# A change to a kernel

A Trainium2 kernel in Tile. Each change is traced through the code before it is run; then its result is given, and at the end why.

## The inputs

From the reference program:

~~~python
D_MODEL = 1024
BATCH = 1
SEQ = 1024
DEPTH = 1
HEAD_DIM = 64
N_MIXERS = 4
GROUP_W = D_MODEL // N_MIXERS
GROUP_HEADS = GROUP_W // HEAD_DIM
CONV_K = 31
GLA_DK = HEAD_DIM // 2
GLA_RANK = 16
GLA_TAU = 16.0
GLA_CHUNK = 64
DIL_PAIRS = ((128, 1), (512, 4), (2048, 16))
DIL_BLOCK = 128
ROPE_THETA = 10000.0
SGU_CHUNK = 128
D_FF = 2816
FFN_CONV_K = 3
EPS = 1e-6
NEG_INF = -1e30
IN_WIDTHS = (
    GROUP_W, GROUP_W,
    GROUP_HEADS * GLA_DK, GROUP_HEADS * GLA_DK,
    GROUP_W, GROUP_W, GLA_RANK,
    GROUP_W, GROUP_W, GROUP_W,
    GROUP_W, GROUP_W,
)
N_IN = sum(IN_WIDTHS)
kernel_name = 'hybrid_four_mixer_block'
_first_inputs = setup_inputs
_narrow_inputs = setup_inputs
~~~

The reference program's inputs, by name, type and shape:

~~~text
x: float32 [1, 1024, 1024]
c: float32 [1, 1024]
ada_w: float32 [1, 1024, 6144]
ada_b: float32 [1, 6144]
ln1_g: float32 [1, 1024]
w_in: float32 [1, 1024, 2576]
conv_w: float32 [1, 31, 256]
conv_b: float32 [1, 256]
cln_g: float32 [1, 256]
cln_b: float32 [1, 256]
gla_w2: float32 [1, 16, 128]
gla_b: float32 [1, 128]
gla_norm_g: float32 [1, 64]
sgu_ln_g: float32 [1, 256]
sgu_ln_b: float32 [1, 256]
sgu_w: float32 [1, 4, 128, 128]
sgu_b: float32 [1, 4, 128]
w_out: float32 [1, 1024, 1024]
ln2_g: float32 [1, 1024]
ffn_up: float32 [1, 1024, 5632]
ffn_conv_w: float32 [1, 3, 5632]
ffn_conv_b: float32 [1, 5632]
ffn_down: float32 [1, 2816, 1024]
lnf_g: float32 [1024]
~~~

## The kernel

This version passes the check below. Parts that the changes do not touch are left out, as marked.

~~~python
from contextlib import ExitStack, contextmanager, nullcontext
import concourse.bass as bass
from concourse import mybir
from concourse._compat import with_exitstack
from concourse.masks import make_identity
F32 = mybir.dt.float32
F32R = mybir.dt.float32r
I32 = mybir.dt.int32
AF = mybir.ActivationFunctionType
ALU = mybir.AluOpType
AX = mybir.AxisListType
P = 128
D = 1024
S = 1024
KT = D // P
NT = S // P
DFF = 2816
FT = DFF // P
CONV_K = 31
EPS = 1e-6
N_M = 15
N_K2 = 5
ADA_1 = ((0,), (1,), (2, 3), (4, 5), (6, 7))
C_AV, C_AG = 0, 256
C_BQ, C_BK, C_BV, C_BG = 512, 640, 768, 1024
C_CQ, C_CK, C_CV = 1296, 1552, 1808
C_DU, C_DV = 2064, 2320
FEAT_COLS = (C_AG + P, C_CQ, C_CK, C_CQ + P, C_CK + P, C_BQ, C_BK)
TOK_COLS = (C_DV, C_DU, C_CV, C_BV)
O_C, O_L1, O_L2, O_CG, O_CB, O_VB, O_GB, O_SB, O_AB = 0, 8, 16, 24, 26, 28, 30, 31, 35
O_CW = 83
O_FW = O_CW + 62
O_FB = O_FW + 132
N_COL = O_FB + 44
@with_exitstack
def trunk(ctx, tc, x, cols, ada_1, ada_2, ada_b, w_a, w_feat, w_tok, w_glr, gla_w2, gla_norm_g,
          sgu_ln_g, sgu_ln_b, sgu_wt, w_out, ffn_up, ffn_down, lnf_g,
          rope_cos, rope_sin, dil_mask, gla_mask, head_mask, out):
    nc = tc.nc
    ve, ac, gp, pe, sy = nc.vector, nc.scalar, nc.gpsimd, nc.tensor, nc.sync
    cst = ctx.enter_context(tc.tile_pool(name="cst", bufs=1))
    big = ctx.enter_context(tc.tile_pool(name="big", bufs=1))
    def t_h(dt=F32R):
        return big.tile([P, 512], dt, tag="h", name="h_t", bufs=32)
    def t_x(dt=F32):
        return big.tile([P, 1024], dt, tag="x1", name="x1_t", bufs=8)
    def t_wf():
        return big.tile([P, 1088], F32, tag="wf", name="wf_t", bufs=2)
    def t_wh():
        return big.tile([P, 1088], F32R, tag="wh", name="wh_t", bufs=4)
    def split(dst_h, dst_l, src, eng):
        ac.copy(dst_h, src)
        eng.tensor_tensor(dst_l, src, dst_h.bitcast(F32), op=ALU.subtract)
    def rsqrt(dst, ss, shape, scale, pool):
        v = pool.tile(shape, F32, tag="rs_v", name="rs_v", bufs=2)
        t = pool.tile(shape, F32, tag="rs_t", name="rs_t", bufs=2)
        ve.tensor_scalar(v, ss, scale, EPS, op0=ALU.mult, op1=ALU.add)
        ve.tensor_scalar(dst.bitcast(I32), v.bitcast(I32), -0.5, 1597463007.0, op0=ALU.mult, op1=ALU.add)
        for _ in range(3):
            ve.tensor_tensor(t, dst, dst, op=ALU.mult)
            ve.scalar_tensor_tensor(t, t, -0.5, v, op0=ALU.mult, op1=ALU.mult)
            ve.scalar_tensor_tensor(dst, t, 1.5, dst, op0=ALU.add, op1=ALU.mult)
    def load_split(src, n, eng=None):
        f = t_wf()
        sy.dma_start(f[:, :n], src)
        h, l = t_wh(), t_wh()
        split(h[:, :n], l[:, :n], f[:, :n], eng or gp)
        return h, l
    def mm3(ps, lh, ll, rh, rl, first, last):
        pe.matmul(ps, ll, rh, start=first, stop=False)
        pe.matmul(ps, lh, rl, start=False, stop=False)
        return pe.matmul(ps, lh, rh, start=False, stop=last)
    def half(g):
        return slice(g * 512, (g + 1) * 512)
    ms = cst.tile([P, NT], F32, name="ms")
    rr = cst.tile([P, NT], F32, name="rr")
    adab1 = cst.tile([P, 2, KT], F32, name="adab1")
    ident = cst.tile([P, P], F32, name="ident")
    make_identity(nc, ident)
    ones = cst.tile([P, P], F32, name="ones")
    gp.memset(ones, 1.0)
    col = cst.tile([P, 384], F32, name="col")
    sy.dma_start(col[:, :N_COL], cols)
    def cc(o, n=1):
        return col[:, o:o + n]
    cond = cst.tile([P, KT], F32, name="cond")
    dec = cst.tile([P, 16], F32, name="dec")
    mod = cst.tile([P, 5, KT], F32, name="mod")
    active = []
    def spawn(g):
        active.append(g)
    def step():
        for g in list(active):
            if next(g, 0) == 0:
                active.remove(g)
    def weave(main, *bgs):
        credit = [0.0] * len(bgs)
        for _ in main:
            for n, (g, rate) in enumerate(bgs):
                credit[n] += rate
                while credit[n] >= 1:
                    credit[n] -= 1
                    next(g, 0)
            step()
    def flush(*gens):
        for g in gens:
            for _ in g:
                step()
        while active:
            step()
    class Weights:
        def __init__(self, srcs):
            self.srcs, self.nd, self.f, self.ready, self.debt = srcs, 0, [], [], 0
        def dma(self):
            if self.nd < len(self.srcs):
                src, n = self.srcs[self.nd]
                f = t_wf()
                sy.dma_start(f[:, :n], src)
                self.f.append((f, n))
                self.nd += 1
        def split(self):
            if not self.f:
                self.dma()
            if self.f:
                f, n = self.f.pop(0)
                h, l = t_wh(), t_wh()
                split(h[:, :n], l[:, :n], f[:, :n], gp)
                self.ready.append((h, l))
                self.dma()
        def get(self):
            if not self.ready:
                self.split()
                self.debt += 1
            return self.ready.pop(0)
        def refill(self):
            yield 1
            if self.debt:
                self.debt -= 1
            else:
                self.split()
    ph1 = ExitStack()
    c1 = ph1.enter_context(tc.tile_pool(name="c1", bufs=1))
    sm1 = ph1.enter_context(tc.tile_pool(name="sm1", bufs=2))
    m1 = ph1.enter_context(tc.tile_pool(name="m1", bufs=1))
    ps1 = ph1.enter_context(tc.tile_pool(name="ps1", bufs=1, space=bass.MemoryType.PSUM))
    def t_m(dt=F32):
        return m1.tile([P, 1024], dt, tag="m", name="m_t", bufs=N_M)
    def p_s():
        return ps1.tile([P, 512], F32, tag="s", name="s_ps", bufs=8)
    def x_load(i):
        sy.dma_start(xt[i], x[i * P:(i + 1) * P, :])
    g1b = c1.tile([P, 1024], F32, name="g1b")
    xt = [t_x() for _ in range(NT)]
    ada_t = {}
    SQ = ((1, 2), (1, 3))
    PM = (4, 0, 0, 0, 0)
    def ada_load(p):
        ada_t[p] = []
        ts = ADA_1[p]
        for q in range(2 * len(ts)):
            f = (t_x() if ts[0] > 3 and q % 2 else t_m())
            sy.dma_start(f, ada_1[2 * ts[0] + q])
            ada_t[p].append(f.rearrange("p (k n) -> p k n", k=4 // len(ts)))
    def ada_block(p, k):
        nk = 4 // len(ADA_1[p])
        return ada_t[p][k // nk][:, k % nk, :]
    def ada_mac(p):
        acc = accs[p] = sm1.tile([P, 512], F32, tag="k2", name="acc1", bufs=N_K2)[:, :256 * len(ADA_1[p])]
        for k in range(PM[p], KT):
            if k == PM[p]:
                r = ve.tensor_scalar(acc, ada_block(p, k), cond[:, k:k + 1], None, op0=ALU.mult)
            else:
                r = ve.scalar_tensor_tensor(acc, ada_block(p, k), cond[:, k:k + 1], acc, op0=ALU.mult, op1=ALU.add)
        mac_last[:] = [r.ins]
    W1 = Weights([(w_a[k], 1024) for k in range(4)] + [(w_feat[FEAT_COLS.index(C_AG + P)], 1024)]
                 + [(w_feat[1], 1024), (w_feat[2], 1024), (w_tok[2, 0], 1024), (w_tok[2, 1], 1024), (w_feat[3], 1024), (w_feat[4], 1024)]
                 + [(w_glr[0], 1088), (w_glr[1], 1088), (w_tok[3, 0], 1024), (w_tok[3, 1], 1024), (w_feat[5], 1024), (w_feat[6], 1024)]
                 + [(w_tok[0, 0], 1024), (w_tok[0, 1], 1024), (w_tok[1, 0], 1024), (w_tok[1, 1], 1024)])
    for i in range(4):
        x_load(i)
    ada_load(0)
    W1.dma()
    ada_load(1)
    for i in range(4, 8):
        x_load(i)
    ada_load(2)
    ac.activation(cond, cc(O_C, 8), AF.Silu)
    ve.tensor_scalar(adab1[:, 0, :], cc(O_AB + 8, 8), 1.0, None, op0=ALU.add)
    ve.tensor_scalar(adab1[:, 1, :], cc(O_AB + 32, 8), 1.0, None, op0=ALU.add)
    def row_scale(tiles, g, outs, pool, on_ac=()):
        rsqrt(rr[:, 4 * g:4 * g + 4], ms[:, 4 * g:4 * g + 4], [P, 4], 1.0 / D, pool)
        for i in range(4):
            r = rr[:, 4 * g + i:4 * g + i + 1]
            if i in on_ac:
                ac.mul(outs[i], tiles[4 * g + i], r)
            else:
                scaled = ve.tensor_scalar(outs[i], tiles[4 * g + i], r, None, op0=ALU.mult)
        return scaled.ins
    @contextmanager
    def after(*ins):
        with ExitStack() as st:
            for i in ins:
                st.enter_context(tc.issue_after(i))
            yield
    def norm_T(rows, k, ps_tile):
        tp = ps_tile()
        for j in range(4):
            pe.transpose(tp[:, j * P:(j + 1) * P], rows[j][:, k * P:(k + 1) * P], ident)
        return tp
    xrT = [t_m() for _ in range(KT)]
    def norm1(g, behind=None):
        xr = xt[4 * g:4 * g + 4]
        for i in range(4):
            m = ms[:, 4 * g + i:4 * g + i + 1]
            if (g, i) in SQ:
                parts = sm1.tile([P, 2], F32, tag="sq2", name="sq2")
                junk = sm1.tile([P, 512], F32, tag="k2", name="junk", bufs=N_K2)
# ... lines 218 to 221 left out
            else:
                with tc.issue_after(behind) if behind else nullcontext():
                    ac.activation(g1b, xr[i], AF.Square, accum_out=m)
        return row_scale(xt, g, xr, sm1, (1, 3))
    def norm1_T(g, ks):
        for k in ks:
            tp = norm_T(xt[4 * g:4 * g + 4], k, p_s)
            (ve.tensor_copy if k in (3, 7) else ac.copy)(xrT[k][:, half(g)], tp)
    hH = [[None, None] for _ in range(KT)]
# ... lines 231 to 233 left out
    def ada_sum(p):
        for n in range(2 * len(ADA_1[p])):
            c = 2 * ADA_1[p][0] + n
            cs = slice(n * P, (n + 1) * P)
            ms_ = [(ada_block(p, k)[:, cs], cond[:, k:k + 1]) for k in range(PM[p])]
            if p in accs:
                ms_.append((accs[p][:, cs], ones[:, 0:1]))
            for i, (w, v) in enumerate(ms_):
                r = pe.matmul(sum_ps[:, c:c + 1], w, v, start=i == 0, stop=i == len(ms_) - 1)
        return r.ins
    def ada_mod(p):
        t0, n = ADA_1[p][0], len(ADA_1[p])
        tp, ks = sum_ps[:, 2 * t0:2 * (t0 + n)], slice(t0, t0 + n)
        ve.tensor_tensor(mod[:, 1, ks], tp[:, 0:n], cc(O_AB + t0, n), op=ALU.add)
        ve.tensor_tensor(mod[:, 0, ks], tp[:, n:2 * n], adab1[:, 0, ks], op=ALU.add)
        ve.tensor_tensor(mod[:, 0, ks], mod[:, 0, ks], cc(O_L1 + t0, n), op=ALU.mult)
    def modulate(ks, g):
        for k in ks:
            hf = xrT[k][:, half(g)]
            hH[k][g], hL[k][g] = t_h(), t_h()
            r = ac.activation(hH[k][g], hf, AF.Identity, bias=mod[:, 1, k:k + 1], scale=mod[:, 0, k:k + 1])
            if g:
                ve.tensor_scalar(hf, hf, mod[:, 0, k:k + 1], mod[:, 1, k:k + 1], op0=ALU.mult, op1=ALU.add)
            else:
                r = ac.activation(hf, hf, AF.Identity, bias=mod[:, 1, k:k + 1], scale=mod[:, 0, k:k + 1])
            gp.tensor_tensor(hL[k][g], hf, hH[k][g].bitcast(F32), op=ALU.subtract)
        return r
    def first(wk, ks, g):
        for k in ks:
            for n in range(3):
                for ft in range(4 - g):
                    cs = slice((k % 2) * 512 + ft * P, (k % 2) * 512 + (ft + 1) * P)
                    r = pe.matmul(a_ps[ft][g], wk[n == 1][:, cs], hL[k][g] if n == 2 else hH[k][g],
                                  start=k == 0 and n == 0, stop=k == KT - 1 and n == 2)
        return r.ins
    sum_ps = p_s()
    ve.memset(sum_ps, 0.0)
    scaled = norm1(0)
    norm1_T(0, range(2))
    with after(scaled):
        ada_mac(0)
        W1.split()
        with after(*mac_last):
            ada_mac(1)
    ada_sum(0)
    wk = W1.get()
    ada_mod(0)
    r0 = modulate(ADA_1[0], 0).ins
    a_ps = [[p_s(), None] for _ in range(4)]
    with after(ada_sum(1)):
# ... lines 284 to 289 left out
    for p in range(1, len(ADA_1)):
# ... lines 291 to 304 left out
        rounded = modulate(ks, 1)
        with tc.issue_after(rounded.ins):
            W1.split()
        if p + 1 < len(ADA_1):
            with after(*mac_last) if p > 1 else after(scaled):
                ada_mac(p + 1)
            ada_sum(p + 1)
        first(wk, ks, 1)
    W1.split()
    def proj_feat(done, halves=(0, 1)):
        wh, wl = W1.get()
# ... lines 316 to 369 left out
    def chain(*gens):
        for g in gens:
            yield from g
# ... lines 373 to 378 left out
    def gate(t, g, val, gt):
        ac.activation(hA[t][:, half(g)], gt, AF.Sigmoid)
        yield 1
        ve.tensor_tensor(hA[t][:, half(g)], val, hA[t][:, half(g)], op=ALU.mult)
# ... lines 383 to 397 left out
    def conv_norm():
        for g in range(2):
            mv = sm1.tile([P, 4, 2], F32, tag="mvD", name="mvA", bufs=2)
            rs = sm1.tile([P, 4], F32, tag="rsD", name="rsA", bufs=2)
            tk = t_m()
            for i in range(0, 4, 2):
# ... lines 404 to 410 left out
                for n in range(2):
                    st = sm1.tile([P, 6], F32, tag="bn", name="bn", bufs=2)
# ... lines 413 to 416 left out
            for i in range(4):
                tv = tk[:, i * 256:(i + 1) * 256]
                ve.tensor_scalar(tv, tv, mv[:, i, 0:1], rs[:, i:i + 1], op0=ALU.subtract, op1=ALU.mult)
            yield 1
            for t in range(2):
# ... lines 422 to 424 left out
                yield 1
                ac.activation(yA[t][:, half(g)], tp, AF.Identity, bias=cc(O_CB + t), scale=cc(O_CG + t))
    def silus():
        for t in range(2):
            ac.activation(yA[t], yA[t], AF.Silu)
            oT[t] = yA[t]
            have.update(((t, 0), (t, 1)))
        for i in range(2):
            ac.activation(sg[i], sg[i], AF.Silu)
            v3 = sg[i].rearrange("p (a e) -> p a e", e=64)
            gp.tensor_tensor(v3, v3, ngb.unsqueeze(1).broadcast_to([P, 16, 64]), op=ALU.mult)
            yield 1
        have.add("sg")
# ... lines 438 to 446 left out
    gp.affine_select(out=wT, in_=wT, pattern=[[0, 4], [1, P]], compare_op=ALU.is_ge, fill=0.0, base=0, channel_multiplier=-1)
    vD, uD = [], []
    def d_v(b, ps):
# ... lines 450 to 458 left out
        mv = sm1.tile([P, 4, 2], F32, tag="mvD", name="mvD", bufs=2)
        rs = sm1.tile([P, 4], F32, tag="rsD", name="rsD", bufs=2)
        for i in range(4):
            st = sm1.tile([P, 6], F32, tag="bn", name="bn", bufs=2)
# ... lines 463 to 465 left out
        for i in range(4):
            vv = v[:, i * 256:(i + 1) * 256]
            ve.tensor_scalar(vv, vv, mv[:, i, 0:1], rs[:, i:i + 1], op0=ALU.subtract, op1=ALU.mult)
        yield 1
        v3 = v.rearrange("p (i n) -> p i n", i=4)
        gp.tensor_tensor(v3, v3, lgb[:, 0:1, :].broadcast_to([P, 4, 256]), op=ALU.mult)
        gp.tensor_tensor(v3, v3, lgb[:, 1:2, :].broadcast_to([P, 4, 256]), op=ALU.add)
    def d_u(b, ps):
# ... lines 474 to 495 left out
        for n in range(2):
# ... lines 497 to 499 left out
            yield 1
            oH[6 + n][q], oL[6 + n][q] = t_h(), t_h()
            split(oH[6 + n][q], oL[6 + n][q], tp, ve)
    cosT, sinT = t_m(), t_m()
    sy.dma_start(cosT, rope_cos)
# ... lines 505 to 507 left out
    def rope(key):
        st = {}
        def done(g, ps):
            if g == 0:
                st["x"], st["y"] = t_m(), t_x()
            X, Y = st["x"], st["y"]
# ... lines 514 to 524 left out
            if key[1] == "0":
                qk[key] = t_m(F32R), t_x(F32R)
                split(*qk[key], Y, gp)
            else:
                qk[key] = Y
        return done
    def c_v(b, ps):
        if b == 0:
            vC.extend([t_m(), t_m()])
        yield 1
        ac.copy(vC[b // 2][:, half(b % 2)], ps)
    conv = conv_taps()
    def gate1(g, ps):
        return gate(1, g, a_ps[1][g], ps)
# ... lines 539 to 545 left out
    def attend(hp, qb):
# ... lines 547 to 552 left out
        mx = sm1.tile([P, 2, 3], F32, tag="mx", name="mx", bufs=4)
        den = mx[:, :, 2]
        scs, ss = [None, None], [None, None]
        def score(hl):
            r = slice(64 * hl, 64 * hl + 64)
            scs[hl] = []
            for c0, c1_ in chunks:
                sc = p_s()
                if hp == 0:
                    mm3(sc[:, :c1_ - c0], q_[0][r, qs], q_[1][r, qs], k_[0][r, c0:c1_], k_[1][r, c0:c1_], True, True)
                else:
                    pe.matmul(sc[:, :c1_ - c0], q_[r, qs], k_[r, c0:c1_], start=True, stop=True)
                scs[hl].append(sc)
        def masked(hl):
            s = ss[hl] = t_m()
            for m, (c0, c1_) in enumerate(chunks):
                mo = 896 - qb * P
                ve.tensor_tensor_reduce(s[:, c0:c1_], scs[hl][m][:, :c1_ - c0], maskT[:, mo + c0:mo + c1_], 1.0, -3e38,
                                        ALU.add, ALU.max, mx[:, hl, m:m + 1])
            if len(chunks) == 2:
                ve.tensor_tensor(mx[:, hl, 0:1], mx[:, hl, 0:1], mx[:, hl, 1:2], op=ALU.max)
            ve.tensor_scalar(mx[:, hl, 0:1], mx[:, hl, 0:1], -0.125, None, op0=ALU.mult)
        def expo(hl):
            s = ss[hl]
            ac.activation(s[:, :n], s[:, :n], AF.Exp, bias=mx[:, hl, 0:1], scale=0.125, accum_out=den[:, hl:hl + 1])
        def normed(hl):
            ve.reciprocal(den[:, hl:hl + 1], den[:, hl:hl + 1])
            if hl == 0:
                gp.tensor_tensor(ss[hl][:, :n], ss[hl][:, :n], den[:, hl:hl + 1].broadcast_to([P, n]), op=ALU.mult)
            else:
                ac.mul(ss[hl][:, :n], ss[hl][:, :n], den[:, hl:hl + 1])
# ... lines 584 to 596 left out
        for b0 in range(0, qb + 1, 4):
            nb = min(4, qb + 1 - b0)
            pts = []
            for hl in range(2):
# ... lines 601 to 603 left out
                pt = sm1.tile([P, 512], F32, tag="k2", name="pt", bufs=N_K2)
# ... lines 605 to 620 left out
    def attention(order):
        for hp, qb in order:
            spawn(attend(hp, qb))
            yield 1
    ngb = c1.tile([P, 64], F32, name="ngb")
    sy.dma_start(ngb, gla_norm_g.rearrange("a b -> (a b)").partition_broadcast(P))
    w2 = c1.tile([16, P], F32, name="w2")
    sy.dma_start(w2, gla_w2)
    gm = c1.tile([P, P], F32, name="gm")
    sy.dma_start(gm, gla_mask)
    bd = c1.tile([P, 256], F32, name="bd")
# ... lines 632 to 649 left out
    def glr_done(i, ps):
        yield 1
        ac.copy(sg[i // 4][:, (i % 4) * 256:(i % 4 + 1) * 256], ps[:, 0:256])
        lrs = sm1.tile([P, 16], F32, tag="lrs", name="lrs", bufs=2)
        ve.tensor_copy(lrs, ps[:, 256:272])
        yield 1
        tp = p_s()
        pe.transpose(tp[0:16, 0:P], lrs, ident)
        yield 1
        ve.tensor_copy(gt["lr"][0:16, i * P:(i + 1) * P], tp[0:16, 0:P])
        if i == NT - 1:
            spawn(gates())
    def gates():
        gY, gE, rst = t_m(), t_m(), gt["lr"]
        for g in range(2):
# ... lines 665 to 667 left out
            ve.tensor_scalar(gY[:, half(g)], tp, cc(O_GB), None, op0=ALU.add)
            ac.activation(gE[:, half(g)], tp, AF.Abs, bias=cc(O_GB))
        gp.memset(rst, 1.0)
        gp.memset(rst[:, 0:1024:64], 0.0)
        ac.activation(gE, gE, AF.Exp, scale=-1.0)
        ac.activation(gE, gE, AF.Ln, bias=1.0)
        yield 1
        ve.scalar_tensor_tensor(gY, gY, 0.0, gE, op0=ALU.min, op1=ALU.subtract)
        bc = gE
        ve.tensor_tensor_scan(bc, rst, gY, 0.0, ALU.mult, ALU.add)
        b3 = bc.rearrange("p (c t) -> p c t", t=64)
        ee = rst
        ve.tensor_tensor(ee.rearrange("p (c t) -> p c t", t=64), b3[:, :, 63:64].broadcast_to([P, 16, 64]), b3, op=ALU.subtract)
        yield 1
        eq, ek = gY, t_m()
        ac.activation(eq, bc, AF.Exp, scale=1.0 / 16)
        ac.activation(ee, ee, AF.Exp, scale=1.0 / 16)
        ac.activation(ek, bc, AF.Exp, scale=-1.0 / 16)
        ac.activation(dec, bc[:, 63:1024:64], AF.Exp, scale=1.0 / 16)
        gt.update(eq=eq, ek=ek, ee=ee)
    def b_q(g, ps):
        yield 1
        e = gt["eq"][:, half(g)]
        ve.scalar_tensor_tensor(e, ps, 32 ** -0.5, e, op0=ALU.mult, op1=ALU.mult)
    def b_k(g, ps):
        yield 1
        for n in ("ek", "ee"):
            e = gt[n][:, half(g)]
            ve.tensor_tensor(e, ps, e, op=ALU.mult)
    def b_v(b, ps):
        if b == 0:
            vB.extend([t_x(), t_x()])
        yield 1
        ac.copy(vB[b // 2][:, half(b % 2)], ps)
    ada_flat = ada_b.rearrange("a b -> (a b)")
    def ada_rest(sec, bc=None):
        for blk in range(4):
            c0 = sec * 1024 + blk * 256
            acc = sm1.tile([P, 256], F32, tag="k1", name="acc2", bufs=4)
            for q in range(4):
                f = sm1.tile([P, 2, 256], F32, tag="k2", name="ad2", bufs=N_K2)
# ... lines 709 to 716 left out
            if bc is not None:
                adb = sm1.tile([P, 256], F32, tag="k1", name="adb", bufs=4)
# ... lines 719 to 725 left out
            else:
# ... lines 727 to 729 left out
                for j in range(2):
                    k = blk * 2 + j
                    if sec != 4:
                        ve.tensor_tensor(mod[:, sec if sec == 3 else 4, k:k + 1], tp[:, j:j + 1], cc(O_AB + sec * 8 + k), op=ALU.add)
                    else:
                        ve.scalar_tensor_tensor(mod[:, 2, k:k + 1], tp[:, j:j + 1], adab1[:, 1, k:k + 1],
                                                cc(O_L2 + k), op0=ALU.add, op1=ALU.mult)
    def modulations():
        yield from ada_rest(2, g1b)
        have.add("g1")
        yield from chain(ada_rest(3), ada_rest(4), ada_rest(5))
# ... lines 741 to 745 left out
    def split_o(kt, g):
        oH[kt][g], oL[kt][g] = t_h(), t_h()
        src = oT[kt][0][:, half(oT[kt][1])] if kt in (2, 3) else oT[kt][:, half(g)]
        split(oH[kt][g], oL[kt][g], src, gp if kt % 2 else ve)
    attz, kvz = [], []
    kez = c1.tile([P, 2, 2, P], F32, name="kez")
    gmb = gm.bitcast(I32).unsqueeze(1).broadcast_to([P, 4, P])
    bdm = bd.bitcast(I32).unsqueeze(1).broadcast_to([P, 2, 256])
    def gla_tiles():
        attz.extend([t_m(), t_m()])
        kvz.append(t_m().rearrange("p (a n) -> p a n", a=2))
        for z in (attz[0], attz[1], kvz[0], kez):
            gp.memset(z, 0.0)
    state = [None]
    def gla_att(q):
        for h in range(4):
            hs = slice(32 * h, 32 * h + 32)
            pa_ = p_s()
            for j in range(4):
                ts = slice((4 * q + j) * P, (4 * q + j + 1) * P)
                pe.matmul(pa_[:, j * P:(j + 1) * P], gt["ek"][hs, ts], gt["eq"][hs, ts], start=True, stop=True)
            at = attz[h // 2][:, half(h % 2)]
            ve.copy_predicated(at.rearrange("p (j n) -> p j n", j=4), gmb, pa_.rearrange("p (j n) -> p j n", j=4))
            if h % 2:
                yield 1
    def gla_tile(q, j, ob):
        T = 4 * q + j
        tp = p_s()
# ... lines 774 to 785 left out
        for c in range(2):
            sts.append(state[0])
            st = sm1.tile([P, 256], F32, tag="k1", name="st", bufs=4)
# ... lines 789 to 807 left out
    def gla(q):
# ... lines 809 to 817 left out
        gp.tensor_tensor(ob, ob, sg[q], op=ALU.mult)
        ss = sm1.tile([P, 16], F32, tag="ssB", name="ssB", bufs=2)
        ve.tensor_reduce(ss, sq.rearrange("p (a e) -> p a e", e=64), axis=AX.X, op=ALU.add)
        rB = sm1.tile([P, 16], F32, tag="rB", name="rB", bufs=2)
        rsqrt(rB, ss, [P, 16], 1.0 / 64, sm1)
        o3 = ob.rearrange("p (a e) -> p a e", e=64)
        ve.tensor_tensor(o3, o3, rB.unsqueeze(2).broadcast_to([P, 16, 64]), op=ALU.mult)
# ... lines 825 to 828 left out
        for n in range(2):
# ... lines 830 to 837 left out
            else:
                oH[2 + n][q], oL[2 + n][q] = t_h(), t_h()
                split(oH[2 + n][q], oL[2 + n][q], tp, ve)
    def splits(pairs):
        for kt, g in pairs:
            while (kt, g) not in have:
                yield 1
            split_o(kt, g)
            yield 1
    def delay(n, g):
        for _ in range(n):
            yield 1
        yield from g
    def linear():
        gla_tiles()
        yield from chain(gla(0), gla(1))
# ... lines 854 to 859 left out
    while "g1" not in have:
        next(ada)
        step()
    x1 = [None] * NT
    KORD = ((0, 1), (4, 5), (6, 7), (2, 3))
    WO = [(q, a) for _ in range(2) for q in range(2) for a in range(4)]
    def out_weights(q, a):
        wo.append(load_split(w_out[q, a], 1024))
    wo = []
    def out_more():
        yield 1
        if WO:
            out_weights(*WO.pop(0))
    def out_proj(g):
        x_again(g)
        for q in range(2):
            pos = [p_s() for _ in range(4)]
            for a in range(4):
                wh, wl = wo.pop(0)
                for i in range(4):
                    ts = slice(i * P, (i + 1) * P)
                    for n, kt in enumerate(KORD[a]):
                        mm3(pos[i], oH[kt][g][:, ts], oL[kt][g][:, ts], wh[:, half(n)], wl[:, half(n)],
                            a == 0 and n == 0, a == 3 and n == 1)
# ... lines 884 to 888 left out
    def out_done(ii, cs, po):
        yield 1
        t = sm1.tile([P, 512], F32, tag="k2", name="mix", bufs=N_K2)
        ve.tensor_tensor(t, po, g1b[:, cs], op=ALU.mult)
        gp.tensor_tensor(x1[ii][:, cs], x1[ii][:, cs], t, op=ALU.add)
    def x_again(g):
        for i in range(4 * g, 4 * g + 4):
            x1[i] = t_x()
            sy.dma_start(x1[i], x[i * P:(i + 1) * P, :])
    h2H = [[None, None] for _ in range(KT)]
    h2L = [[None, None] for _ in range(KT)]
    dr = ctx.enter_context(tc.tile_pool(name="dr", bufs=1, space=bass.MemoryType.DRAM))
    x1d = [dr.tile([P, 1024], F32, name=f"x1d{i}") for i in range(NT)]
    hd = [dr.tile([P, 512], F32, name=f"hd{k}") for k in range(KT)]
    def norm2_col(g, k, xr, hf, ps):
        tp = norm_T(xr, k, ps)
        ve.tensor_scalar(hf, tp, mod[:, 2, k:k + 1], mod[:, 3, k:k + 1], op0=ALU.mult, op1=ALU.add)
    def norm2(g):
        xr = [t_m() for _ in range(4)]
        for i in range(4):
            ac.activation(xr[i], x1[4 * g + i], AF.Square, accum_out=ms[:, 4 * g + i:4 * g + i + 1])
        row_scale(x1, g, xr, sm1)
        for i in range(4 * g, 4 * g + 4):
            sy.dma_start(x1d[i], x1[i])
        yield 1
        for k in range(KT):
            hf = sm1.tile([P, 512], F32, tag="k2", name="hf", bufs=N_K2)
            norm2_col(g, k, xr, hf, p_s)
            h2H[k][g], h2L[k][g] = t_h(), t_h()
            split(h2H[k][g], h2L[k][g], hf, gp if k % 2 else ve)
            sy.dma_start(hd[k], hf)
            yield 1
    out_weights(*WO.pop(0))
    out_weights(*WO.pop(0))
    for _ in range(4):
        next(lin, 0)
        step()
    sp = splits([(kt, 0) for kt in (2, 3)] + [(kt, 1) for kt in (4, 5, 0, 1)])
    for _ in range(2):
        next(sp, 0)
        next(lin, 0)
        step()
    weave(out_proj(0), (lin, 0.59), (sp, 0.7), (ada, 2.2))
    flush(lin, sp, ada)
    n0 = norm2(0)
    weave(out_proj(1), (n0, 0.75))
    flush(n0)
    ph1.close()
    ph2 = ctx.enter_context(tc.tile_pool(name="ph2", bufs=1, reuse_waits="tile"))
    ps2 = ctx.enter_context(tc.tile_pool(name="ps2", bufs=1, space=bass.MemoryType.PSUM, reuse_waits="tile"))
    def p_c(tag="c", bufs=1):
        return ps2.tile([P, 512], F32, tag=tag, name=tag + "_ps", bufs=bufs)
    def p_a():
        return p_c("a", 2)
    def p_e():
        return p_c("e")
    def p_y():
        return ps2.tile([P, 1024], F32, tag="y", name="y_ps", bufs=2)
    def t_4(dt=F32, name="m4_t"):
        return ph2.tile([P, 1024], dt, tag="m4", name=name, bufs=7)
    def t_t(dt=F32R):
        return ph2.tile([P, 512], dt, tag="ht", name="ht_t", bufs=24)
    def lo(t):
        return t[:, 0:512]
    def hi(t):
        return t[:, 512:1024]
    def up_conv(f, z, y):
        ac.activation(y, z, AF.Identity, bias=cc(O_FB + f), scale=cc(O_FW + 88 + f))
        for n in (1, 2):
            ve.scalar_tensor_tensor(y[:, n:], z[:, :S - n], cc(O_FW + 88 - 44 * n + f), y[:, n:], op0=ALU.mult, op1=ALU.add)
    NJ = FT // 2
    pd = [{} for _ in range(NJ)]
    wt = [{} for _ in range(NJ)]
    even = []
    def gated(f, ya, yb):
        pt = t_x()
        ac.activation(pt, ya, AF.Silu)
        ve.tensor_tensor(ya, pt, yb, op=ALU.mult)
        yield 1
        ac.copy(pt, ya)
        j, d = f // 2, pd[f // 2]
        if f % 2 == 0:
            d["11"] = dr.tile([P, 512], F32, name=f"p11_{j}")
            s_ = t_4()
            ve.tensor_tensor(lo(s_), lo(ya), hi(pt), op=ALU.subtract)
            even.append((pt, s_))
            yield 1
            sy.dma_start(d["11"], lo(pt))
            return
        pe_, s3 = even.pop(0)
        po, ps_ = dr.tile([P, 1024], F32, name=f"po_{j}"), [dr.tile([P, 1024], F32, name=f"ps{n}_{j}") for n in range(2)]
        d.update({"12": lo(po), "22": hi(po), "S1": lo(ps_[0]), "S2": hi(ps_[0]), "S3": lo(ps_[1]), "S4": hi(ps_[1])})
        s1 = t_4()
        ve.tensor_tensor(lo(s1), hi(pe_), hi(ya), op=ALU.add)
        ve.tensor_tensor(hi(s1), hi(ya), lo(s3), op=ALU.subtract)
        ve.tensor_tensor(hi(s3), lo(ya), hi(s1), op=ALU.subtract)
        yield 1
        sy.dma_start(po, pt)
        yield 1
        sy.dma_start(ps_[0], s1)
        yield 1
        sy.dma_start(ps_[1], s3)
    def weight_sums(j):
        we, wo_ = t_x(), t_x()
        for t, f in ((we, 2 * j), (wo_, 2 * j + 1)):
            sy.dma_start(t, ffn_down[f * P:(f + 1) * P, :])
        yield 1
        yield 1
        ve.tensor_tensor(lo(we), hi(we), lo(we), op=ALU.subtract)
        yield 1
        ve.tensor_tensor(hi(we), hi(wo_), hi(we), op=ALU.subtract)
        yield 1
        ve.tensor_tensor(hi(wo_), hi(wo_), lo(we), op=ALU.subtract)
        yield 1
        ve.tensor_tensor(lo(wo_), lo(wo_), hi(wo_), op=ALU.subtract)
        yield 1
        de, do = dr.tile([P, 1024], F32, name=f"we_{j}"), dr.tile([P, 1024], F32, name=f"wo_{j}")
        sy.dma_start(de, we)
        sy.dma_start(do, wo_)
        wt[j] = {"T1": lo(de), "T3": hi(de), "T4": lo(do), "T2": hi(do)}
    T = {n: [None] * 4 for n in ("11", "21", "22", "T1", "T2", "T3", "T4")}
    for k in range(4):
        T["11"][k] = (h2H[k][0], h2L[k][0])
        T["21"][k] = (h2H[k + 4][0], h2L[k + 4][0])
    ops, pairs, za = {}, {}, {}
    EARLY = 7
    def early_weights(f):
        a = t_4() if f in (2, 3) else t_wf()
        sy.dma_start(a[:, :1024], ffn_up[f])
        for p, s in (("P1", lo(a)), ("P2", hi(a))):
            if f in (2, 3):
                ops[f, p] = t_t(), t_t()
            else:
                t = t_wh()
                ops[f, p] = lo(t), hi(t)
            split(*ops[f, p], s, ve if f < 4 else gp)
    def raw_weights(f):
        if f < FT:
            r = pairs[f] = dict(a=t_4(), b=t_4())
            sy.dma_start(r["a"], ffn_up[f])
            sy.dma_start(r["b"], ffn_up[FT + f])
    def left(f, p):
        r = pairs[f]
        a, b = r["a"], r["b"]
        if "s12" not in r:
            r["s12"] = t_wf()
            s1, s2 = lo(r["s12"]), hi(r["s12"])
            gp.tensor_tensor(s1, lo(b), hi(b), op=ALU.add)
            gp.tensor_tensor(s2, s1, lo(a), op=ALU.subtract)
        if p == "P7":
            r["s34"] = t_wf()
            gp.tensor_tensor(lo(r["s34"]), lo(a), lo(b), op=ALU.subtract)
        if p == "P3":
            gp.tensor_tensor(hi(r["s34"]), hi(a), hi(r["s12"]), op=ALU.subtract)
        src = dict(P1=lambda: lo(a), P2=lambda: hi(a), P6=lambda: hi(r["s12"]), P5=lambda: lo(r["s12"]),
                   P7=lambda: lo(r["s34"]), P3=lambda: hi(r["s34"]), P4=lambda: hi(b))[p]()
        t = t_wh()
        ops[f, p] = lo(t), hi(t)
        split(*ops[f, p], src, gp)
    SEQ = ("P1", "P2", "P6", "P5", "P7", "P3", "P4")
    RIGHT = dict(P1="11", P2="21", P6="T2", P5="T1", P7="T3", P3="22", P4="T4")
    def chain_mm(ps, lh, ll, rh, rl, start, stop):
        pe.matmul(ps, ll, rh, start=start, stop=False, skip_group_check=True)
        pe.matmul(ps, lh, rl, start=False, stop=False, skip_group_check=True)
        return pe.matmul(ps, lh, rh, start=False, stop=stop, skip_group_check=True)
    def product(ps, f, p, start):
        th, tl = ops.pop((f, p))
        for k in range(4):
            rh, rl = T[RIGHT[p]][k]
            ks = slice(k * P, (k + 1) * P)
            chain_mm(ps, th[:, ks], tl[:, ks], rh, rl, start and k == 0, k == 3)
    banks = {}
    def early_1(*fs):
        for f in fs:
            za[f], banks[f] = t_x(), p_a()
            product(banks[f], f, "P1", True)
            ac.copy(hi(za[f]), banks[f])
    def early_2(*fs):
        for f in fs:
            product(banks[f], f, "P2", False)
            ac.copy(lo(za[f]), banks[f])
    raw = {}
    tps = [p_c, p_e, lambda: lo(p_y()), lambda: lo(p_y())]
    hfs = {}
    def token_rows(n):
        tp = [norm_T(x1[4:], k, tps[2 * (n % 2) + m]) for m, k in enumerate((n, n + 4))]
        b12, b22 = hfs[n] = [t_t(F32) if n < 3 else ph2.tile([P, 512], F32, tag="k2", name="hf2", bufs=2) for _ in range(2)]
        sc, sh = (mod[:, r, n + 4:n + 5] for r in (2, 3))
        ac.activation(b12, tp[0], AF.Identity, bias=dsh[:, n:n + 1], scale=mod[:, 2, n:n + 1])
        ac.activation(b22, tp[1], AF.Identity, bias=sh, scale=sc)
        ve.scalar_tensor_tensor(b12, tp[1], sc, b12, op0=ALU.mult, op1=ALU.subtract)
    def token_split(name, n, src, tile, eng):
        T[name][n] = tile(), tile()
        split(*T[name][n], src, eng)
    def block_T2(n):
        b11 = lo(raw[n])
        ve.tensor_tensor(b11, b11, hfs[n][0], op=ALU.add)
        token_split("T2", n, b11, t_t, ve)
    def block_T1(n):
        token_split("22", n, hfs[n][1], t_h, gp)
        ve.tensor_tensor(hfs[n][1], hfs[n][1], lo(raw[n]), op=ALU.subtract)
        token_split("T1", n, hfs[n][1], t_t, ve if n % 2 else gp)
    def block_T3(n):
        token_split("T3", n, hfs[n][0], t_t, gp)
    def block_T4(n):
        b21 = hi(raw[n])
        ve.tensor_tensor(b21, b21, lo(raw[n]), op=ALU.subtract)
        token_split("T4", n, b21, t_h, ve if n % 2 else gp)
    dsh = ph2.tile([P, 32], F32, name="dsh")[:, 0:4]
    ve.tensor_tensor(dsh, mod[:, 3, 0:4], mod[:, 3, 4:8], op=ALU.subtract)
    for f in range(2):
        early_weights(f)
    for i in range(4, NT):
        junk = p_y()
        ac.activation(junk, x1[i], AF.Square, accum_out=ms[:, i:i + 1])
        sy.dma_start(x1d[i], x1[i])
    row_scale(x1, 1, x1[4:], ph2)
    early_weights(2)
    for n in range(4):
        raw[n] = t_4()
        sy.dma_start(lo(raw[n]), hd[n])
        sy.dma_start(hi(raw[n]), hd[n + 4])
    early_1(0, 1)
    early_2(0, 1)
    early_weights(3)
    early_weights(4)
    token_rows(0)
    early_1(2, 3)
    token_rows(1)
    block_T2(0)
    early_2(2, 3)
    early_weights(5)
    token_rows(2)
    block_T2(1)
    early_1(4)
    token_rows(3)
    block_T2(2)
    block_T2(3)
    early_2(4)
    early_weights(6)
    early_1(5, 6)
    for n in range(4):
        block_T1(n)
    for n in range(4):
        block_T3(n)
    for n in range(4):
        block_T4(n)
    early_2(5, 6)
    def gate_rows():
        g = t_4()
        for n in range(2):
            dg = t_x()
            tp = p_e()
            for j in range(4):
                gp.tensor_scalar(dg[:, j * P:(j + 1) * P], ident, mod[:, 4, 4 * n + j:4 * n + j + 1], None, op0=ALU.mult)
            for j in range(4):
                js = slice(j * P, (j + 1) * P)
                pe.matmul(tp[:, js], ones, dg[:, js], start=True, stop=True)
            ac.copy(g[:, half(n)], tp)
        return g
    SEQ2 = SEQ
    LEFT2 = dict(P1="11", P2="12", P6="S2", P5="S1", P7="S3", P3="S4", P4="22")
    RIGHT2 = dict(P6="T2", P5="T1", P7="T3", P4="T4")
    PLAIN2 = dict(P1=(0, 0), P2=(1, 0), P3=(1, 1))
    PART = dict(P1=(0, 0), P2=(0, 0), P6=(0, 1), P5=(1, 1), P7=(1, 1), P3=(0, 1), P4=(1, 0))
    todo2 = [(p, j) for p in SEQ2 for j in range(NJ)]
    raw2, ops2 = {}, {}
    def load2(n):
        if n >= len(todo2):
            return
        p, j = todo2[n]
        r = raw2[n] = t_wf() if n % 4 == 3 and n > 11 else t_4()
        sy.dma_start(lo(r), pd[j][LEFT2[p]])
        if p in RIGHT2:
            src = wt[j][RIGHT2[p]]
        else:
            odd, c = PLAIN2[p]
            src = ffn_down[(2 * j + odd) * P:(2 * j + odd + 1) * P, c * 512:(c + 1) * 512]
        sy.dma_start(hi(r), src)
    def split2(n):
        if n >= len(todo2):
            return
        r = raw2.pop(n)
        ops2[n] = t_t(), t_t(), t_h(), t_h()
        split(*ops2[n][:2], lo(r), ve)
        split(*ops2[n][2:], hi(r), gp)
    LEAD, LOADS2, LEAD2 = 3, 10, 8
    todo = [(f, p) for f in range(FT) for p in SEQ[2 if f < EARLY else 0:]]
    raw_weights(0)
    for n in range(LEAD):
        left(*todo[n])
    last_f, sums = None, iter(range(NJ))
    for n, (f, p) in enumerate(todo):
        if f != last_f:
            last_f = f
            raw_weights(f + 1)
            if f not in za:
                za[f] = t_x()
            zb, ba = t_x(), p_a()
        if n + LEAD < len(todo):
            left(*todo[n + LEAD])
        if p == "P5" and f >= EARLY and (f - EARLY) * NJ // 13 != (f - EARLY + 1) * NJ // 13 and f < EARLY + 13:
            spawn(weight_sums(next(sums)))
        if p in ("P1", "P6", "P7", "P4"):
            if p == "P6" and f < EARLY:
                ac.copy(ba, hi(za[f]))
            product(ba, f, p, p == "P1")
            ac.copy(dict(P1=lo(za[f]), P6=hi(za[f]), P7=hi(zb), P4=lo(zb))[p], ba)
            if p == "P7":
                ve.tensor_tensor(hi(zb), bc_, hi(zb), op=ALU.add)
        elif p == "P5":
            bc_ = p_c()
            product(bc_, f, p, True)
            ve.tensor_tensor(hi(za[f]), bc_, hi(za[f]), op=ALU.add)
        else:
            be = p_e()
            product(be, f, p, True)
            dst = lo(za[f]) if p == "P2" else hi(za[f])
            ve.tensor_tensor(dst, be, dst, op=ALU.add)
        if p == "P3":
            ya = p_y()
            up_conv(f, za[f], ya)
        if p == "P4":
            yb = p_y()
            up_conv(FT + f, zb, yb)
            spawn(gated(f, ya, yb))
        if f == FT - 2 and p == "P4":
            g2b = gate_rows()
        left_ = len(todo) - n - 1
        if left_ < LOADS2:
            load2(LOADS2 - 1 - left_)
        if left_ < LEAD2:
            split2(LEAD2 - 1 - left_)
        step()
    ssq = ph2.tile([P, NT, 4], F32, name="ssq")
    lnf = []
    def norm_scale():
        t = t_4()
        lnf.append(t)
        sy.dma_start(t, lnf_g.rearrange("a b -> (a b)").partition_broadcast(P))
        yield 1
        yield 1
        yield 1
        ve.tensor_scalar(t, t, -1.0 / 8192, None, op0=ALU.mult)
    def final_rows():
        for i in range(4):
            ac.activation(p_y(), x1[i], AF.Square, accum_out=ms[:, i:i + 1])
        yield 1
        rsqrt(rr[:, 0:4], ms[:, 0:4], [P, 4], 1.0 / D, ph2)
        ve.tensor_scalar(rr[:, 0:4], rr[:, 0:4], -8192.0, None, op0=ALU.mult)
        yield 1
        for i in range(4):
            r = rr[:, i:i + 1]
            if i % 2:
                ac.mul(x1[i], x1[i], r)
                gp.tensor_tensor(x1[i], x1[i], lnf[0], op=ALU.mult)
            else:
                ve.scalar_tensor_tensor(x1[i], x1[i], r, lnf[0], op0=ALU.mult, op1=ALU.mult)
            yield 1
            if i:
                sy.dma_start(out[(i - 1) * P:i * P, :], x1[i - 1])
        yield 1
        sy.dma_start(out[3 * P:4 * P, :], x1[3])
    def final(i, nh, again):
        ss = ssq[:, i, :]
        cs = half(nh)
        junk = t_h(F32)
        ac.activation(junk, x1[i][:, cs], AF.Square, accum_out=ss[:, 0:1])
        (ve if again else gp).tensor_tensor(x1[i][:, cs], x1[i][:, cs], lnf[0][:, cs], op=ALU.mult)
        yield 1
        ve.tensor_scalar(ss[:, nh + 1:nh + 2], ss[:, 0:1], 1.0 / D, ss[:, 2 - nh:3 - nh] if again else EPS, op0=ALU.mult, op1=ALU.add)
        if again:
            v, w, u = ss[:, nh + 1:nh + 2], rr[:, i:i + 1], ss[:, 3:4]
            ve.tensor_scalar(w.bitcast(I32), v.bitcast(I32), -0.5, 1597463007.0, op0=ALU.mult, op1=ALU.add)
            for c in (1.0, -2.0, 16.0):
                ve.scalar_tensor_tensor(u, w, v, w, op0=ALU.mult, op1=ALU.mult)
                ve.scalar_tensor_tensor(w, u, 3.0 * c * c, w, op0=ALU.subtract, op1=ALU.mult)
            ac.mul(x1[i][:, half(1 - nh)], x1[i][:, half(1 - nh)], w)
            ve.tensor_scalar(x1[i][:, cs], x1[i][:, cs], w, None, op0=ALU.mult)
            sy.dma_start(out[i * P:(i + 1) * P, :], x1[i])
    def evict(p, i, ps):
        th, c = PART[p]
        ii, cs = 4 * th + i, half(c)
        t = t_h(F32)
        ve.tensor_tensor(t, ps, g2b[:, cs], op=ALU.mult)
        yield 1
        (ve if p == "P4" else gp).tensor_tensor(x1[ii][:, cs], x1[ii][:, cs], t, op=ALU.add)
        yield 1
        if p == "P7":
            yield from final(ii, 1, False)
        if p == "P3" and i == 3:
            yield from final_rows()
        if p == "P4":
            yield from final(ii, 0, True)
    def evict_now(p, i, ps):
        g = evict(p, i, ps)
        next(g)
        active.append(g)
    def mm_block(n, i, ps, start):
        lh, ll, rh, rl = ops2[n]
        js = slice(i * P, (i + 1) * P)
        chain_mm(ps, lh[:, js], ll[:, js], rh, rl, start, todo2[n][1] == NJ - 1)
    TAIL = 7
    for n, (p, j) in enumerate(todo2):
        load2(n + LOADS2)
        split2(n + LEAD2)
        if p == "P1":
            if 1 <= j <= NT:
                x1[j - 1] = t_x()
                sy.dma_start(x1[j - 1], x1d[j - 1])
            if j == 0:
                xa = [p_a(), p_c(), p_a(), p_e()]
        if p == "P2" and j == 2:
            spawn(norm_scale())
        if p in ("P2", "P5") and j == 0:
            ys = [p_y(), p_y()]
            xb = [lo(ys[0]), hi(ys[0]), lo(ys[1]), hi(ys[1])]
        bank = xb if p in ("P2", "P5", "P3") else xa
        start = p in ("P1", "P2", "P5") and j == 0
# ... lines 1308 to 1363 left out
def kernel(**inputs):
# ... lines 1365 to 1369 left out
    for name, a in host_arrays(inputs).items():
        arrays[f"in_{name}"] = a
        args.append(nc.dram_tensor(f"in_{name}", a.shape, mybir.dt.from_np(a.dtype), kind="ExternalInput").ap())
    out = nc.dram_tensor("out", (S, D), F32, kind="ExternalOutput").ap()
# ... lines 1374 to 1378 left out
~~~

## The check

Each version is built for the chip and then run in the instruction-level simulator with its race detector on. The run must end, and the outputs must be finite and agree with the reference within bounds. A version can fail by a data race, a semaphore race, a deadlock, NaN or inf, wrong values, a read of memory that it has not written, or a refusal by the build. The simulator fills memory that was never written with NaN and refuses most reads of bytes that still belong to an earlier tile. Tile gives a tile its slot at its first write; tiles of one tag take their slots in the order in which the code first writes them, while other ready work may be reordered; a deadlock over slots is found when the kernel is built.

## Change 1, to the kernel above

~~~diff
--- before.py
+++ after.py
@@ -50,7 +50,7 @@
         return big.tile([P, 1088], F32R, tag="wh", name="wh_t", bufs=4)
     def split(dst_h, dst_l, src, eng):
         ac.copy(dst_h, src)
-        eng.tensor_tensor(dst_l, src, dst_h.bitcast(F32), op=ALU.subtract)
+        return eng.tensor_tensor(dst_l, src, dst_h.bitcast(F32), op=ALU.subtract)
     def rsqrt(dst, ss, shape, scale, pool):
         v = pool.tile(shape, F32, tag="rs_v", name="rs_v", bufs=2)
         t = pool.tile(shape, F32, tag="rs_t", name="rs_t", bufs=2)
@@ -1067,42 +1067,43 @@
         for f in fs:
             product(banks[f], f, "P2", False)
             ac.copy(lo(za[f]), banks[f])
-    raw = {}
-    tps = [p_c, p_e, lambda: lo(p_y()), lambda: lo(p_y())]
-    hfs = {}
+    raw, tok = {}, {}
     def token_rows(n):
-        tp = [norm_T(x1[4:], k, tps[2 * (n % 2) + m]) for m, k in enumerate((n, n + 4))]
-        b12, b22 = hfs[n] = [t_t(F32) if n < 3 else ph2.tile([P, 512], F32, tag="k2", name="hf2", bufs=2) for _ in range(2)]
-        sc, sh = (mod[:, r, n + 4:n + 5] for r in (2, 3))
-        ac.activation(b12, tp[0], AF.Identity, bias=dsh[:, n:n + 1], scale=mod[:, 2, n:n + 1])
-        ac.activation(b22, tp[1], AF.Identity, bias=sh, scale=sc)
-        ve.scalar_tensor_tensor(b12, tp[1], sc, b12, op0=ALU.mult, op1=ALU.subtract)
+        if n == 0:
+            d, s_ = p_c(), p_e()
+        else:
+            y = p_y()
+            d, s_ = lo(y), hi(y)
+        b22 = t_t(F32) if n < 2 else ph2.tile([P, 512], F32, tag="k2", name="hf2", bufs=2)
+        tok[n] = d, s_, b22
+        for k, t, o in ((n, d, d), (n + 4, s_, b22)):
+            norm_T(x1[4:], k, lambda: t)
+            ac.activation(o, t, AF.Identity, bias=mod[:, 3, k:k + 1], scale=mod[:, 2, k:k + 1])
+        ve.tensor_tensor(d, b22, d, op=ALU.subtract)
     def token_split(name, n, src, tile, eng):
         T[name][n] = tile(), tile()
-        split(*T[name][n], src, eng)
+        return split(*T[name][n], src, eng).ins
     def block_T2(n):
-        b11 = lo(raw[n])
-        ve.tensor_tensor(b11, b11, hfs[n][0], op=ALU.add)
-        token_split("T2", n, b11, t_t, ve)
+        d, s_, b22 = tok[n]
+        token_split("T3", n, d, t_t, ve)
+        ve.tensor_tensor(d, lo(raw[n]), d, op=ALU.add)
+        return token_split("T2", n, d, t_t, ve)
     def block_T1(n):
-        token_split("22", n, hfs[n][1], t_h, gp)
-        ve.tensor_tensor(hfs[n][1], hfs[n][1], lo(raw[n]), op=ALU.subtract)
-        token_split("T1", n, hfs[n][1], t_t, ve if n % 2 else gp)
-    def block_T3(n):
-        token_split("T3", n, hfs[n][0], t_t, gp)
+        d, s_, b22 = tok[n]
+        b21 = hi(raw[n])
+        ve.tensor_tensor(s_, b22, d, op=ALU.subtract)
+        ve.tensor_tensor(b21, b21, d, op=ALU.subtract)
+        token_split("T1", n, s_, t_t, ve)
     def block_T4(n):
-        b21 = hi(raw[n])
-        ve.tensor_tensor(b21, b21, lo(raw[n]), op=ALU.subtract)
-        token_split("T4", n, b21, t_h, ve if n % 2 else gp)
-    dsh = ph2.tile([P, 32], F32, name="dsh")[:, 0:4]
-    ve.tensor_tensor(dsh, mod[:, 3, 0:4], mod[:, 3, 4:8], op=ALU.subtract)
+        token_split("22", n, tok[n][2], t_h, gp)
+        token_split("T4", n, hi(raw[n]), t_h, gp)
     for f in range(2):
         early_weights(f)
     for i in range(4, NT):
         junk = p_y()
         ac.activation(junk, x1[i], AF.Square, accum_out=ms[:, i:i + 1])
         sy.dma_start(x1d[i], x1[i])
-    row_scale(x1, 1, x1[4:], ph2)
+    row_scale(x1, 1, x1[4:], ph2, on_ac=(1, 3))
     early_weights(2)
     for n in range(4):
         raw[n] = t_4()
@@ -1129,8 +1130,6 @@
     early_1(5, 6)
     for n in range(4):
         block_T1(n)
-    for n in range(4):
-        block_T3(n)
     for n in range(4):
         block_T4(n)
     early_2(5, 6)
~~~

### Trace

1. The hunks, in order.
- Hunk 1: `split` returns its subtract instruction; no buffer changes.
- Hunk 2a: `tps`, `hfs` go. `token_rows(n)` takes PSUM `d, s_`: tags "c" and "e" (bufs=1 each) for n=0, `lo`/`hi` of one "y" tile (bufs=2) for n=1..3. `b22` is tag "ht" for n<2, tag "k2" (bufs=2) for n=2,3. `d` is modulated in place in PSUM.
- Hunk 2b: `token_split` returns `.ins`. `block_T2` splits T3 from `d`, adds `lo(raw[n])` into `d`, splits T2.
- Hunk 2c: `block_T1` writes `s_ = b22 - d` and `b21 -= d`, splits T1. `block_T3` goes. `block_T4` splits "22" and T4 on gp.
- Hunk 2d: `dsh` goes; `row_scale` gets `on_ac=(1, 3)`.
- Hunk 3: the `block_T3` loop goes.

2. Hunk 1 and `.ins`. The kernel already takes `.ins` from a VectorE result in `row_scale` (`scaled.ins`). `token_split` now takes it from a `tensor_tensor` result on ve or gp. The values returned by `block_T2` are discarded, so no ordering edge is added.

3. `on_ac=(1, 3)`. Tiles i=1,3 run `ac.mul(outs[i], tiles[4+i], r)` in place on SBUF. i=0,2 still bind `scaled`, so `return scaled.ins` has a value. The products are unchanged.

4. Values. Is the algebra preserved? Write B12 for the modulated column n and B22 for column n+4.
- Old: `b12 = tp1*sc - (tp0*sc_n + sh_n - sh_{n+4}) = B22 - B12 `, checking signs: `B22 - B12 = tp1*sc + sh_{n+4} - tp0*sc_n - sh_n`, equal.
- New: `d` = B12 by activation, then `d = b22 - d` = B22 - B12. T3 matches, and is split before `d` changes.
- T2: `d = lo(raw[n]) + d` = B11 + T3, as before.
- T1: old `b22 - T2`; new `s_ = b22 - d` with `d` = T2.
- T4: old `b21 - T2`; new `b21 - d`, the same.
- "22": `b22` is no longer overwritten, so the later split reads B22.
All five right operands agree with the passing version.

5. Operand legality. The Trainium skill, "PSUM — Partial Sum Buffer", states that a VectorE instruction takes at most one tensor input from PSUM, that engine writes to PSUM need 4-byte dtypes, and that GpSimd has no PSUM access.
- `ve.tensor_tensor(d, b22, d)`: one PSUM input, F32 output.
- `ve.tensor_tensor(d, lo(raw[n]), d)`, `(s_, b22, d)`, `(b21, b21, d)`: one PSUM input each.
- Splits from `d` and `s_` use ve: PSUM source plus SBUF `dst_h`.
- gp splits read `b22` and `hi(raw[n])`, both SBUF.
- `ac.activation(d, d, ...)` is one engine on one bank.
Each operand is legal for its engine.

6. Writers before readers. `d` and `s_` each get four transposes of 128 columns, 512 in all, from `norm_T`. `b22` is written whole by its activation before `d = b22 - d`. `lo(y)` and `hi(y)` are 2048 bytes each, separate banks. No read precedes its write.

7. Lifetime of the "y" slots. The lines are `ps2.tile([P, 1024], F32, tag="y", name="y_ps", bufs=2)` and `y = p_y()` in `token_rows`. Banks: c 1, e 1, a 2, y 2×2, total 8. In the old code a "y" tile held only `tp`, and was released inside `token_rows` after its activation and `scalar_tensor_tensor`. Now `d` and `s_` are last touched in `block_T1(n)` and its T1 split. The loop by hand:
- Four `junk = p_y()` tiles: written once by Square, released at once.
- n=0: "c" and "e", held to `block_T1(0)`.
- n=1: y1 takes a slot, held to `block_T1(1)`.
- n=2: y2 takes the other slot, held to `block_T1(2)`.
- n=3: y3 needs a slot, so its first transpose waits for the release of y1 (or y2).
In program order `token_rows(3)` stands before every `block_T1`. Can `block_T1(1)` and its split complete before y3's first write?

8. Data needs of `block_T1(1)`. `s_ = b22 - d` needs `tok[1]` after `block_T2(1)` and `raw[1]`; none of it comes from n=3. By data alone it could be moved ahead. But y1's last readers are `ac.copy(dst_h, s_)` and the ve subtract in `token_split("T1", 1, s_, t_t, ve)`, and these first-write two "ht" tiles.

9. First-write order of tag "ht" (bufs=24), as the code writes:
- `early_weights(2)`: 4 tiles, numbers 1–4.
- `early_weights(3)`: 5–8.
- `token_rows(0)` b22: 9; `token_rows(1)` b22: 10.
- `block_T2(0)`: T3 and T2 pairs, 11–14.
- `block_T2(1)`: 15–18.
- `block_T2(2)`: 19–22.
- `block_T2(3)`: 23–26.
- `block_T1(0..3)`: 27–28, 29–30, 31–32, 33–34.
Tiles of one tag are first written in code order. So 29 and 30, the T1 split for n=1, come after 23–26.

10. The cycle. Tile 23 is written by `ac.copy(dst_h, src)` with `src` = `d` = `lo(y3)` in `token_split("T3", 3, ...)`. That needs the transposes into y3. These need a "y" slot. y1 is released only after tiles 29–30 are written, y2 only after 31–32. Both come after tile 23. So y3 waits on 29–30, which wait on 23, which waits on y3. No reordering of other work opens this, because both occupants of the two slots sit behind tile 23 in the "ht" order.

11. Does an unused slot exist? "y" has bufs=2 and tags do not share slots; "a" tiles are `[P, 512]` under their own tag. n=0 alone avoids "y", which leaves three tiles alive together on two slots.

12. Remaining places.
- "ht" count: 34 tiles, 8 of which (f=2,3 operands) are released after `early_2(2, 3)`. Tiles 33–34 need the slots of 9–10, the `b22` of n=0,1, released after the "22" splits in `block_T4`. Those write tag "h", not "ht", so they can move earlier if "h" slots are free; this is not shown to block.
- "k2": two tiles on two slots, n=2 and n=3.
- "c" and "e" are next taken by P5 and P3, after `block_T1(0)`; `early_1` and `early_2` use tag "a" only.
- Removed `block_T3` and `dsh` carry no manual waits; Tile derives all semaphores and serialises ScalarE and VectorE on one bank.
- The tail of the second loop is left out and is not guessed at.

13. Weighing. Values, operands and first writes hold (steps 4–6). The cycle of step 10, between the two "y" slots and the first-write order of "ht", exists on every schedule and arises before any simulation. The tight "ht" count is only a possible second fault. The forecast is a deadlock over slots, found when the kernel is built.

Verdict before the run: it deadlocks (chance of passing: 6 in 100).

### Result

The version deadlocked.

~~~text
DeadlockException: Deadlock detected!
Tile y_ps_5143 (needed by I-5145, InstMatmult from kernel.py::208) is waiting for a slot of tag 'y' of pool 'ps2' (bufs=2); all of that tag's slots are held by y_ps_5050, y_ps_5106.
Tile x1_t_5128 (needed by I-5142, InstTensorCopy from kernel.py::1065) is waiting for a slot of tag 'x1' of pool 'big' (bufs=8); all of that tag's slots are held by x1_t_4462, x1_t_4464, x1_t_4466, x1_t_4468, x1_t_4932, x1_t_4947, x1_t_5020, x1_t_5035.
Tile a_ps_5211 (needed by I-5212, InstMatmult from kernel.py::1051) is waiting for a slot of tag 'a' of pool 'ps2' (bufs=2); all of that tag's slots are held by a_ps_5129, a_ps_5196.
Tile wh_t_5314 (needed by I-5315, InstTensorCopy from kernel.py::52) is waiting for a slot of tag 'wh' of pool 'big' (bufs=4); all of that tag's slots are held by wh_t_5003, wh_t_5103, wh_t_5189, wh_t_5192.
Tile wf_t_5366 (needed by I-5367, InstTensorTensor from kernel.py::1036) is waiting for a slot of tag 'wf' of pool 'big' (bufs=2); all of that tag's slots are held by wf_t_5311, wf_t_5320.
If the tiles on a line above must be live at the same time, raise bufs= for their tag or give some of them another tag.
  line 1373, in kernel: with _tile.TileContext(nc, schedule_with_timeline_sim=True) as tc:
~~~

## Trying a fix

Step 10 already found this fault. The message's `y_ps_5143` is n=3's tile, first written by the transpose at line 208; `y_ps_5050` and `y_ps_5106` are n=1's and n=2's. The first must finish `block_T1(1)` before `token_rows(3)`, so that its "ht" pair precedes tile 23.

~~~diff
--- before.py
+++ after.py
@@ -1122,4 +1122,5 @@
     token_rows(2)
     block_T2(1)
+    block_T1(1)
     early_1(4)
     token_rows(3)
@@ -1129,5 +1130,5 @@
     early_weights(6)
     early_1(5, 6)
-    for n in range(4):
+    for n in (0, 2, 3):
         block_T1(n)
     for n in range(4):
~~~

`block_T1(1)` now needs only `tok[1]`, `raw[1]` and "ht" tiles 19 and 20, so one "y" slot frees before n=3. Its transposes then release `x1[4:]` for `za[4]`. The "ht" total stays 34 on 24 slots: eight return after `early_2(2, 3)`, two after the "22" splits, whose "h" tiles total 32. A hidden fault in that tight return or in the in-place PSUM work remains possible, but passing is more likely. Chance of passing: 80 in 100.

The patched version passed the check.

The run confirms that two "y" slots suffice once `block_T1(1)` is written before `token_rows(3)`, and that the "ht" count closes with the "22" splits left in `block_T4`; the patched version was not run on a chip. The patch cures the fault, giving up overlap of n=1's "y" tile with n=3's. "the "22" splits, whose "h" tiles total 32" is false: they write 8; 32 also counts T4's 8 and the 16 in `h2H` and `h2L`.

## Why change 1 failed

The rule is the check's own: tiles of one tag are first written in code order. If a holder's last reader first-writes a tile that comes, in such a tag's order, after a tile whose first write needs the waiting tile, the holder cannot be released first. Before the change a "y" tile of `token_rows` held only `tp`, and its last readers, the activation and `scalar_tensor_tensor` inside that function, wrote only `b12` and `b22`, which stand before the tiles of every later block in their tags' order, so its release did not depend on any later block.

On a chip. The build stops while the instructions are being ordered, so no program exists and nothing reaches a chip.

The trace in hindsight. Steps 7, 9 and 10 decided it, and they hold. The message confirms the tag and two holders, but does not name the "ht" link.

The "ht" doubt of step 12 is settled for the patched version: it leaves the "22" splits in `block_T4` and passes, with 34 tiles on 24 slots. In "h" order "22" for n=1 comes after T4 for n=0, but that T4 needs only `block_T1(0)`, so the last T1 split still gets its slots.

To carry over. When a change keeps a PSUM tile alive past the function that took it, count the tiles of that tag alive together against bufs. Then check whether each holder's last reader, or work that it depends on, first-writes a tile that follows, in its tag's code order, work that needs the waiting slot.
